# A change to a kernel

A Trainium2 kernel in raw Bass. Each change is traced through the code before it is run; then its result is given, and at the end why.

## The inputs

From the reference program:

~~~python
D_MODEL = 2048
BATCH = 1
SEQ = 256
DEPTH = 1
MIX_WIDTH = D_MODEL
HEAD_DIM = 128
ATTN_WIDTH = MIX_WIDTH // 2
ATTN_HEADS = ATTN_WIDTH // HEAD_DIM
POOL_WIDTH = MIX_WIDTH - ATTN_WIDTH
POOL_WINDOWS = (2, 4, 8, 16)
POOL_GROUPS = len(POOL_WINDOWS)
POOL_GROUP_WIDTH = POOL_WIDTH // POOL_GROUPS
IN_WIDTH = 3 * ATTN_WIDTH + POOL_WIDTH
MOBA_BLOCK = 256
MOBA_TOPK = 3
Q_CHUNK = 64
REL_BUCKETS = 32
REL_MAX_DIST = 1024
D_FF = 256 * ((8 * D_MODEL // 3 + 255) // 256)
CONV_WIDTH = 3
EPS = 1e-6
NEG = -1e30
DEPTH_2 = 2
N_META = 16
GRID_W = 64
EPS_2 = 1e-5
N_EVEN = (DEPTH_2 + 1) // 2
N_ODD = DEPTH_2 // 2
SSD_HEAD_DIM = 64
SSD_WIDTH = D_MODEL
SSD_HEADS = SSD_WIDTH // SSD_HEAD_DIM
SSD_GROUPS = 8
SSD_STATE = 128
SSD_GN = SSD_GROUPS * SSD_STATE
SSD_CONV = 5
SSD_CONV_CH = SSD_WIDTH + 2 * SSD_GN
CHUNK = 128
CONV_WIDTH_2 = D_MODEL
CONV_KERNEL = 31
IN_E = sum(IN_E_SIZES)
OUT_E = SSD_WIDTH + CONV_WIDTH_2
NA_HEAD_DIM = 64
NA_WIDTH = D_MODEL
NA_KH = 8
NA_KW = 16
def setup_inputs(seed=0):
    out = dict(first_inputs(seed))
    for name, value in second_inputs(seed + 1).items():
        if name != "x":
            out[name + "_2"] = value
    return out
def setup_inputs(seed=0):
    import zlib
    import numpy as np
    out = dict(_drawn_inputs(seed))
    spreads = {}
    factors = {'attn_norm_g': 3.832,
     'q_norm_g': 8.0,
     'k_norm_g': 8.0,
     'ffn_norm_g': 3.633,
     'conv_b': 7.642,
     'e_norm_g_2': 3.909,
     'e_conv_b_2': 3.938,
     'e_ssd_norm_g_2': 6.029,
     'e_dw_b_2': 8.0,
     'e_ln_g_2': 8.0,
     'e_ln_b_2': 8.0,
     'o_norm_g_2': 8.0,
     'o_rpb_2': 8.0,
     'final_norm_g_2': 22.183,
     'e_D_2': 64.0}
    for name, (base, spread) in spreads.items():
        noise = np.random.default_rng([zlib.crc32(name.encode()), seed]).standard_normal(out[name].shape)
        drawn = base * np.exp(spread * noise) if base else spread * noise
        out[name] = __import__('jax').numpy.asarray(drawn.astype(out[name].dtype))
    for name, factor in factors.items():
        out[name] = (out[name] * factor).astype(out[name].dtype)
    return out
~~~

## The kernel

This version passes the check below. Parts that the changes do not touch are left out, as marked.

~~~python
from contextlib import ExitStack
import concourse.bass as bass
import numpy as np
from concourse import mybir
P = 128
D = 2048
KT = D // P
META = 16
SEQ = 256
TOK = META + SEQ
HEADS = 8
FF = 5632
FT = FF // P
RING = 4
CW = 8 * P
LEAD = 3
# ... lines 17 to 19 left out
TAPS = 31
# ... lines 21 to 27 left out
ADD, SUB, MUL, MAX = ALU.add, ALU.subtract, ALU.mult, ALU.max
# ... lines 29 to 50 left out
DW = (432, 656)
YSEGS = (((0, 0, 272), (P, 272, 144), (2 * P, 416, 16)), ((0, 0, 128), (0, 128, 256), (0, 384, 272)))
def program(nc, io):
    ctx = ExitStack()
    with ctx:
        base = 16512
        arena = [base]
        def at(name, cols, dtype=F32, offset=None):
            size = 2 if dtype == BF16 else 4
            shape, n = [P, cols], cols * size
            if offset is None:
                offset = arena[0]
                arena[0] += -(-n // 32) * 32
            return nc.alloc_sbuf_tensor_at(name, shape, dtype, offset=offset)
        raw = [at(f"raw{s}", CW) for s in range(RING)]
        whi = [at(f"whi{s}", CW, F32R) for s in range(RING)]
        wlo = [at(f"wlo{s}", CW, F32R) for s in range(RING)]
# ... lines 68 to 70 left out
        Y = arena[0]
# ... lines 72 to 84 left out
        U = arena[0]
# ... lines 86 to 110 left out
        yah = at("yah", KT * TOK, F32R, Y)
        yal = at("yal", KT * TOK, F32R, Y + 17408)
        cx = at("cx", 32 * TOK, F32, Y + 34816)
        zb = at("zb", KT * TOK, F32, Y + 34816)
        uc = at("uc", KT * TOK, F32, Y + 52224)
        ybh = at("ybh", KT * TOK, F32R, Y + 52224)
        ybl = at("ybl", KT * TOK, F32R, Y + 34816)
        w = Y + 69632
# ... lines 119 to 127 left out
        dtr = at("dtr", 3 * 64, F32, U + 1088)
        acsr = at("acsr", 3 * 64, F32, U + 1088 + 768)
        xr = [at(f"xr{n}", 3 * SEQ, F32, w + n * 3072) for n in range(2)]
        cbm = [at(f"cbm{n}", DW[n], F32, w + 6144 + n * 1728) for n in range(2)]
# ... lines 132 to 146 stand in the diff
        mean = at("mean", TOK, F32, w + 7744)
        lacc = at("lacc", TOK, F32, w + 8832)
        lrs = at("lrs", TOK, F32, w + 9920)
        ars = at("ars", TOK, F32, w + 11008)
        lt = at("lt", TOK, F32, w + 12096)
        le = at("le", TOK, F32, w + 13184)
        yt = at("yt", TOK, F32, w + 14272)
        lsq = at("lsq", 2 * TOK, F32, w + 15360)
        oh = at("oh", KT * SEQ, F32R, Y)
        ol = at("ol", KT * SEQ, F32R, Y + 16384)
        n0 = Y + 34816
# ... lines 158 to 168 left out
        nez = at("nez", SEQ, F32, n0 + 18240)
        no = at("no", SEQ, F32, n0 + 19264)
        result = at("result", KT * SEQ, F32, n0 + 20480)
        brows = nc.dram_tensor("bias_rows", (P, HEADS * 384), F32, kind="Internal").ap()
# ... lines 173 to 178 stand in the diff
                sems[name] = ctx.enter_context(nc.semaphore(name))
            return sems[name]
        for s_ in range(RING):
            sem(f"raw_in{s_}")
        def chunk(phase, i, j):
            return i * PHASES[phase][1] + (first(phase, 1) + j)
        def turn(phase, i, j):
            return i * (PHASES[phase][1] // RING) + (first(phase, 1) + j) // RING
# ... lines 187 to 190 left out
        def wait_chunk_done(eng, phase, i, j):
            eng.wait_ge(sem("chunk_done"), chunk(phase, i, j) + (1 + RING))
        def wait_lo(eng, phase, i, j):
            eng.wait_ge(sem("lo_done"), chunk(phase, i, j) + (1 + RING))
        class Chain:
# ... lines 196 to 198 left out
            def begin(self, i=0, per=0, start=0):
                self.i, self.per, self.start, self.k = i, per, start, 0
            def mark(self, ins):
                ins.then_inc(self.sem, 1)
                self.k += 1
            def wait(self, back=0):
                n = self.base + self.k - back
                if self.per:
                    n = self.i * self.per + (n - self.start * self.per)
                self.eng.wait_ge(self.sem, n)
            def link(self, ins):
                self.mark(ins)
                self.wait()
            def end(self, n=1):
                assert self.per in (0, self.k), f"{self.k} steps, not {self.per}"
                self.base += n * self.k
                self.begin()
        def tok(t, k, i, per, off, n, wide=TOK):
            if isinstance(i, int):
                o = (per * i + k) * wide + off
                return t[:, o:o + n]
            return t[:, bass.ds(i * (per * wide) + (k * wide + off), n)]
# ... lines 221 to 225 left out
        def ncol(t, k, i, per, rows=P):
# ... lines 227 to 232 left out
        def _(sp):
# ... lines 234 to 236 left out
            sp.dma_start(raw[0][:, :], io["w_qkvp"][0][:, 0:CW]).then_inc(sem("raw_in0"), 16)
            sp.dma_start(x[:, half:2 * half], io["x_tok"][:, half:2 * half]).then_inc(sem("x_in2"), 16)
            def load(phase, i, j, weights, tiles, k, off, width):
                s = j % RING
                sp.wait_ge(sem("lo_done"), chunk(phase, i, j) + 1)
                n = i * tiles + k
                src = weights[n] if isinstance(n, int) else \
                    weights[bass.ds(n, 1), :, :].rearrange("a p n -> p (a n)")
                sp.dma_start(raw[s][:, 0:width], src[:, off:off + width]).then_inc(sem(f"raw_in{s}"), 16)
# ... lines 246 to 278 left out
            def rpb_row(n):
                src = bass.AP(tensor=io["rpb"].tensor, offset=(4 + n) * P,
                              ap=[[15 * P, 2 * NPAIR], [0, 64], [1, P]])
                sp.dma_start(nrows[:, n].rearrange("h (q n) -> h q n", q=64),
                             src).then_inc(sem("nrows_out"), 16)
# ... lines 284 to 299 left out
            with sp.Fori(0, NPAIR) as i:
                for j in range(4):
                    load("na", i, j, io["w_na"], 4, j // 2, (j % 2) * CW, CW)
                sp.wait_ge(sem("chunk_done"), chunk("na", 0, 0) + RING)
                sp.wait_ge(sem("btr_free"), i * 2 + 2)
                for h in range(2):
                    for half in range(2):
                        rows = nrows[bass.ds(i * 2 + h, 1), 1 - half:7 - half, 63:63 + 64 * (P - 1)]
                        rows = rows.rearrange("a r (q n) -> q (a r) n", n=P - 1)[:, :, 0:64]
                        sp.dma_start(btr[64 * half:64 * half + 64, 384 * h:384 * h + 384].rearrange(
                            "q (r n) -> q r n", r=6), rows).then_inc(sem("btr_in"), 16)
# ... lines 311 to 313 left out
            for n in range(4):
                sp.wait_ge(sem("result_ready"), 4 * (n + 1))
                o = slice(n * 4 * SEQ, (n + 1) * 4 * SEQ)
# ... lines 317 to 319 left out
        def _(pool):
            pool.sem_inc(sem("btr_free"), 2)
            def decay_rows(g, v, dst):
                k, d = divmod(v, 2)
# ... lines 324 to 358 stand in the diff
                for h in range(2):
                    o = slice(384 * h, 384 * h + 384)
                    ins = nc.gpsimd.tensor_tensor(btm[:, o], btr[:, o], cmask[:, :], ADD)
                    ins.then_inc(sem("btr_free"), 1)
        @block.scalar
        def _(act):
# ... lines 365 to 372 left out
            def split(phase, i, j, lead=LEAD):
                s = (j + lead) % RING
                act.wait_ge(sem(f"raw_in{s}"), turn(phase, i, j + lead) * 16 + 16)
                act.wait_ge(sem("chunk_done"), chunk(phase, i, j) + (lead + 1))
                A.copy(whi[s][:, :], raw[s][:, :]).then_inc(sem("hi_done"), 1)
            def evacuated(phase, i, k):
                act.wait_ge(sem("bank_free"), tile(phase, i, k) + 3)
            def square(src, k, n):
                act.wait_ge(sem("acc_done"), n + 1)
                A.activation(sq[:, k * TOK:k * TOK + TOK], src, ACT.Square).then_inc(sem("sq_done"), 1)
# ... lines 383 to 386 left out
            def gate(out, src, func, ready, scale=1.0):
                A.activation(out, src, func, scale=scale).then_inc(sem(ready), 1)
# ... lines 389 to 411 left out
            for j in range(LEAD):
# ... lines 413 to 421 left out
                A.copy(whi[j][:, :], raw[j][:, :]).then_inc(sem("hi_done"), 1)
# ... lines 423 to 484 left out
            A.activation(ea[0:64, 0:1], vcol("a_log", rows=64), ACT.Exp)
            A.activation(dtb[0:64, :], dta[0:64, :], ACT.Exp, scale=-1.0).then_inc(sem("dt_exp"), 1)
            def xbc(i, before):
                split("xbc", i, 0)
                if before:
                    act.wait_ge(sem("c5_ready"), i * 2)
                    gate(tok(cx, -1, i, 2, 0, TOK), c5[1][:, :], ACT.Silu, "cx_ready")
                split("xbc", i, 1)
                split("xbc", i, 2)
                act.wait_ge(sem("c5_ready"), i * 2 + 1)
                gate(tok(cx, 0, i, 2, 0, TOK), c5[0][:, :], ACT.Silu, "cx_ready")
                split("xbc", i, 3)
            table(SILU)
            xbc(0, False)
            with act.Fori(1, 16) as i:
                xbc(i, True)
# ... lines 501 to 507 stand in the diff
                    act.wait_ge(sem("y_done"), i * 4 + (v + 1))
                    for h in range(2):
                        for n, ((rows, o, w_), (t0, _, _)) in enumerate(zip(SEGS[1], YSEGS[1])):
                            ins = A.activation(eb[0:rows, h * DW[1] + o:h * DW[1] + o + w_],
                                               rows_of[v][0:rows, h * TOK + t0:h * TOK + t0 + w_],
                                               ACT.Relu, scale=-1.0,
                                               bias=ncol(acsr, n * 64 + 32 + 2 * k + h, i, 4, rows))
                    ins.then_inc(sem("folded"), 1)
# ... lines 516 to 522 stand in the diff
                             scale=(1.0, -1.0)[d]).then_inc(sem("e_done"), 1)
            def zexp(i, k):
                evacuated("ssd", i, k)
# ... lines 526 to 549 stand in the diff
                    split("glu", i, j)
# ... lines 551 to 565 stand in the diff
            for j in range(4):
                split("outa", 0, j)
            with act.Fori(0, 8) as i:
                for k in range(2):
                    act.wait_ge(sem("ln_diff"), i * 2 + (k + 1))
                    act.wait_ge(sem("ln_acc"), i * 2 + (k + 1))
                    A.activation(lsq[:, k * TOK:k * TOK + TOK], tok(uc, k, i, 2, 0, TOK),
                                 ACT.Square).then_inc(sem("ln_sq"), 1)
            norm(4)
            ch.end()
            def outa(i, splits):
                for j in range(4):
                    if splits:
                        split("outa", i, j)
                    if j in (0, 2):
                        act.wait_ge(sem("lt_ready"), i * 2 + (j // 2 + 1))
                        gate(le[:, :], lt[:, :], ACT.Silu, "le_ready")
# ... lines 583 to 627 left out
        def _(pe):
            T = nc.tensor
            pe.sem_inc(sem("chunk_done"), RING)
# ... lines 631 to 645 left out
            def stream_x(phase, i, j, off=0, n=TOK):
                product(phase, i, j, j // 2, xh, xl, ktiles(j), TOK, off, n, j % 2 == 0, j % 2 == 1)
# ... lines 648 to 722 left out
            stream_x("up", 0, 0, META, SEQ)
            pe.wait_ge(sem("xs_ready"), 16 + 16)
            stream_x("up", 0, 1, META, SEQ)
            pe.wait_ge(sem("acc_done"), 2 + 32)
            norm(1)
            stream_x("up", 0, 2, META, SEQ)
            stream_x("up", 0, 3, META, SEQ)
            with pe.Fori(1, 44) as i:
                for j in range(4):
                    stream_x("up", i, j, META, SEQ)
            with pe.Fori(0, 8) as i:
# ... lines 734 to 736 left out
                    product("down", i, j, j // 6, fh, fl, kts, SEQ, 0, SEQ, j % 6 == 0, j % 6 == 5)
            for j in range(4):
                pe.wait_ge(sem("xs_ready"), 32 + 4 * (j + 1))
                if j == 3:
# ... lines 741 to 749 stand in the diff
                            ident[0:64, 0:64])
# ... lines 751 to 756 stand in the diff
                T.matmul(bank[6][:, 0:TOK], bg[:, 0:P], c_all, start=True, stop=True)
                T.matmul(bank[7][:, 0:TOK], bg[:, P:2 * P], c_all, start=True, stop=True)
                T.matmul(bank[5][0:16, 0:TOK], bg[:, 2 * P:TOK], c_all, start=True, stop=True
                         ).then_inc(sem("cb_done"), 1)
                for k in range(2):
                    for n in range(2):
                        T.transpose(bank[4][:, n * SEQ + k * P:n * SEQ + k * P + P],
# ... lines 764 to 797 stand in the diff
            pe.wait_ge(sem("acc_done"), 2 + 64)
            norm(3)
            pe.wait_ge(sem("ya_ready"), 16)
# ... lines 801 to 807 stand in the diff
                            j % 2 == 1)
            outa(0)
            pe.wait_ge(sem("ln_acc"), 2 + 16)
            T.matmul(bank[2][:, 0:TOK], ones[:, :], lacc[:, :], start=True,
                     stop=True).then_inc(sem("ss_done"), 1)
            with pe.Fori(1, 8) as i:
                outa(i)
            with pe.Fori(0, 8) as i:
# ... lines 816 to 887 left out
        def _(dve):
            V = nc.vector
            ch = Chain(dve, "vector_steps")
            dve.sem_inc(sem("lo_done"), RING)
            dve.sem_inc(sem("bank_free"), 2)
            dve.sem_inc(sem("acc_done"), 2)
            dve.sem_inc(sem("ln_acc"), 2)
            dve.sem_inc(sem("btm_free"), 1)
            def split(phase, i, j, lead=LEAD):
                s = (j + lead) % RING
                dve.wait_ge(sem("hi_done"), chunk(phase, i, j) + (lead + 1))
                V.tensor_tensor(wlo[s][:, :], raw[s][:, :], whi[s][:, :].bitcast(F32),
                                SUB).then_inc(sem("lo_done"), 1)
# ... lines 901 to 907 left out
            def both(src, hi_, lo_, gain):
                ch.link(V.tensor_scalar(hi_, src, gain, None, MUL))
                return V.scalar_tensor_tensor(out=lo_, in0=src, scalar=gain, in1=hi_.bitcast(F32),
                                              op0=MUL, op1=SUB)
# ... lines 912 to 914 left out
            def add_square(k, n):
                dve.wait_ge(sem("sq_done"), n + 1)
                dve.wait_ge(sem("acc_done"), n + 2)
                V.tensor_tensor(acc[:, :], acc[:, :], sq[:, k * TOK:k * TOK + TOK],
                                ADD).then_inc(sem("acc_done"), 1)
# ... lines 920 to 924 left out
            def norm(n, out, e, src=None, temp=acc):
                dve.wait_ge(sem("ss_done"), n + 1)
                V.tensor_scalar(nv[:, :], bank[2][:, 0:TOK], 1.0 / D, e, MUL,
                                ADD).then_inc(sem("nv_ready"), 1)
# ... lines 929 to 934 left out
            for half in range(2):
                dve.wait_ge(sem(("x_in", "x_in2")[half]), 16)
                with dve.Fori(4 * half, 4 * half + 4) as i:
                    for k in range(2):
                        dve.wait_ge(sem("xh_ready"), i * 2 + (k + 1))
                        V.scalar_tensor_tensor(out=tok(xl, k, i, 2, 0, TOK), in0=tok(x, k, i, 2, 0, TOK),
                                               scalar=vcol("g_attn", k, i, 2),
                                               in1=tok(xh, k, i, 2, 0, TOK).bitcast(F32),
                                               op0=MUL, op1=SUB).then_inc(sem("xs_ready"), 1)
                        add_square(k, i * 2 + k)
                for s in ((0,), (1, 2))[half]:
                    dve.wait_ge(sem("hi_done"), s + 1)
                    V.tensor_tensor(wlo[s][:, :], raw[s][:, :], whi[s][:, :].bitcast(F32),
                                    SUB).then_inc(sem("lo_done"), 1)
# ... lines 949 to 981 left out
            def qkv(i, attn):
# ... lines 983 to 998 left out
                V.tensor_scalar(vq[:, :], bank[2][:, :], 1.0 / P, EPS1, MUL,
                                ADD).then_inc(sem("vq_ready"), 1)
# ... lines 1001 to 1028 left out
            def mix(g, src, shift):
                w_ = 2 << g
                for k in range(2):
# ... lines 1032 to 1035 left out
                    ins = V.scalar_tensor_tensor(out=praw[:, m:m + SEQ], in0=src[:, t:t + SEQ],
# ... lines 1037 to 1048 left out
            for n in range(8):
                dve.wait_ge(sem("pool_mm"), n + 1)
                src, o = pbank("pool", n)[:, 0:SEQ], slice((8 + n) * SEQ, (9 + n) * SEQ)
                gain = vcol("pool_scale", n)
                ch.link(V.tensor_scalar(fh[:, o], src, gain, None, MUL))
                V.scalar_tensor_tensor(out=fl[:, o], in0=src, scalar=gain, in1=fh[:, o].bitcast(F32),
                                       op0=MUL, op1=SUB).then_inc(sem("bank_free"), 1)
            dve.wait_ge(sem("bank_free"), tile("pool", 0, 7) + 3)
            for n in range(8):
                dve.sem_inc(sem("y_ready"), 1)
# ... lines 1059 to 1100 left out
            with dve.Fori(0, 44) as i:
# ... lines 1102 to 1112 left out
                both_of(cg[:, :], tok(fh, 0, i, 1, 0, SEQ, SEQ),
                        tok(fl, 0, i, 1, 0, SEQ, SEQ)).then_inc(sem("f_ready"), 1)
# ... lines 1115 to 1141 left out
            V.tensor_tensor(acs[32:64, :], dta[32:64, :], acs[32:64, :],
                            SUB).then_inc(sem("acs_ready"), 1)
            for n in range(2):
                ch.mark(V.memset(pad5[n][:, 0:2], 0.0))
                ch.link(V.memset(pad5[n][:, TOK + 2:TOK + 4], 0.0))
            ch.end()
            def conv5(i, k):
                split("xbc", i, 2 * k)
                split("xbc", i, 2 * k + 1)
                scaled("xbc", i, 2 * k + 1, k, pad5[k][:, 2:TOK + 2], rs[0])
                def c(n):
                    return vcol("conv5", 6 * k + n, i, 12)
                if not isinstance(i, int):
                    dve.wait_ge(sem("cx_ready"), i * 2 + (k - 1))
                ch.link(V.tensor_scalar(c5[k][:, :], pad5[k][:, 0:TOK], c(0), c(5), MUL, ADD))
                for n in range(1, 5):
                    ins = V.scalar_tensor_tensor(out=c5[k][:, :], in0=pad5[k][:, n:n + TOK],
                                                 scalar=c(n), in1=c5[k][:, :], op0=MUL, op1=ADD)
# ... lines 1160 to 1198 stand in the diff
                    for n, ((rows, o, w_), (t0, _, _)) in enumerate(zip(SEGS[d], YSEGS[d])):
                        m0 = 0 if d == 0 else (3 - n) * P
                        ins = V.tensor_tensor(cbm[d][0:rows, o:o + w_],
                                              bank[(6, 7, 5)[n]][0:rows, t0:t0 + w_],
                                              tri[0:rows, m0:m0 + w_], MUL)
                ch.link(ins)
            def turned(i):
                dve.wait_ge(sem("y_done"), i * 4 + 2)
                for d in range(2):
                    dt_ = dtr[:, 96 * d + 12 * i:96 * d + 12 * i + 12] if isinstance(i, int) else \
                        dtr[:, bass.ds(i * 12 + 96 * d, 12)]
                    dt_ = dt_.rearrange("p (h n) -> p n h", n=3)
                    for k in range(2):
                        V.tensor_tensor(
                            xr[d][0:16, 2 * SEQ + k * P:2 * SEQ + k * P + P].rearrange("p (h c) -> p h c", h=2),
                            bank[6 + k][0:16, TOK:TOK + P].rearrange("p (h c) -> p h c", h=2),
                            dt_[0:16, 2, 2 * k:2 * k + 2].unsqueeze(2).to_broadcast([16, 2, 64]), MUL)
                    V.tensor_tensor(
                        xr[d][:, 0:2 * SEQ].rearrange("p (n h c) -> p n h c", n=2, h=4),
# ... lines 1218 to 1292 stand in the diff
                                                  MUL, ADD)
                        elif n == 1:
# ... lines 1295 to 1319 stand in the diff
            ch.end()
            for j in range(1, 4):
                split("outa", 0, j)
            with dve.Fori(0, 8) as i:
                for k in range(2):
                    uct = tok(uc, k, i, 2, 0, TOK)
                    V.tensor_tensor(uct, uct, mean[:, :], SUB).then_inc(sem("ln_diff"), 1)
                for k in range(2):
                    dve.wait_ge(sem("ln_sq"), i * 2 + (k + 1))
                    dve.wait_ge(sem("ln_acc"), i * 2 + (k + 2))
                    V.tensor_tensor(lacc[:, :], lacc[:, :], lsq[:, k * TOK:k * TOK + TOK],
                                    ADD).then_inc(sem("ln_acc"), 1)
            norm(4, lrs, EPS2)
            ch.end()
            def outa(i, splits):
                for k in range(2):
                    if splits:
                        split("outa", i, 2 * k)
                    uct, zbt = tok(uc, k, i, 2, 0, TOK), tok(zb, k, i, 2, 0, TOK)
                    ch.link(V.scalar_tensor_tensor(out=lt[:, :], in0=uct, scalar=vcol("ln_g", k, i, 2),
                                                   in1=lrs[:, :], op0=MUL, op1=MUL))
                    V.tensor_scalar(lt[:, :], lt[:, :], vcol("ln_b", k, i, 2), None,
                                    ADD).then_inc(sem("lt_ready"), 1)
                    if splits:
                        split("outa", i, 2 * k + 1)
                    wait_chunk_done(dve, "outa", i, 2 * k + 1)
                    freed("outa", i, k, V.tensor_tensor(yt[:, :], pbank("outa", k)[:, 0:TOK],
                                                        ars[:, :], MUL))
# ... lines 1348 to 1352 left out
                    both_of(lt[:, :], tok(ybh, k, i, 2, 0, TOK),
                            tok(ybl, k, i, 2, 0, TOK)).then_inc(sem("yb_ready"), 1)
# ... lines 1355 to 1366 left out
            def nsoft_in(i, u):
# ... lines 1368 to 1373 left out
                ins = V.tensor_tensor(nsc[b_][:, META:TOK], bank[3 + b_][:, META:TOK],
# ... lines 1375 to 1468 left out
def _layout(i):
# ... lines 1470 to 1476 left out
    c31 = _cols(np.concatenate([i["e_dw_w_2"][0], i["e_dw_b_2"]], axis=0))
# ... lines 1478 to 1492 left out
    z_b, v_, g_ = (at_dt + 64 + D * k for k in range(3))
    w_dt = np.concatenate([e_in[:, at_dt:at_dt + 64], np.zeros((D, 64), f)], axis=1)
    glu = [_tiles(e_in[:, o:o + D]) for o in (g_, v_, z_b)]
    glu = np.stack(glu, axis=1).reshape(-1, P, D)
# ... lines 1497 to 1529 left out
def kernel(**inputs):
# ... lines 1531 to 1535 left out
    io = {k: nc.dram_tensor(k, a.shape, mybir.dt.from_np(a.dtype), kind="ExternalInput").ap()
          for k, a in arrays.items()}
    io["out"] = nc.dram_tensor("out", (P, KT * SEQ), F32, kind="ExternalOutput").ap()
# ... lines 1539 to 1542 left out
~~~

## The check

Each version is built for the chip and then run in the instruction-level simulator with its race detector on. The run must end, and the outputs must be finite and agree with the reference within bounds. A version can fail by a data race, a semaphore race, a deadlock, NaN or inf, wrong values, a read of memory that it has not written, or a refusal by the build. The simulator fills memory that was never written with NaN and refuses most reads of bytes that still belong to an earlier tile.

## Change 1, to the kernel above

~~~diff
--- before.py
+++ after.py
@@ -132,15 +132,15 @@
         ef = at("ef", 2 * DW[0], F32, w + 10496)
         eb = at("eb", 2 * DW[1], F32, w + 13952)
         ez = at("ez", TOK, F32, w + 19200)
-        nst_ = at("nst_", 12, F32, w + 20288)
         za, bg = [nv, nt], rs[1]
         xs = [at(f"xs{n}", TOK, F32, U + 2624 + n * 1088) for n in range(2)]
+        efa = [ef, at("ef_a", 2 * DW[0], F32, Y + 8 * TOK * 4)]
+        efb = [ef, at("ef_b", 2 * DW[0], F32, Y + 34816 + 24 * TOK * 4)]
         bca = [at(f"bca{v}", 2 * TOK, F32, Y + 17408 + (8 + 2 * v) * TOK * 4) for v in range(4)]
         bcb = [at(f"bcb{v}", 2 * TOK, F32, Y + 34816 + (0, 2, 4, 16)[v] * TOK * 4) for v in range(4)]
         gt = at("gt", TOK, F32, w)
         vt2 = at("vt2", TOK, F32, w + 1088)
         zt = at("zt", TOK, F32, w + 2176)
-        eg = at("eg", TOK, F32, w + 3264)
         c31 = at("c31", TOK, F32, w + 4352)
         u31 = at("u31", TOK + 30, F32, w + 5440)
         lsum = at("lsum", TOK, F32, w + 6656)
@@ -173,6 +173,8 @@
         arows = nc.dram_tensor("decay_rows", (64, TOK), F32, kind="Internal").ap()
         nrows = nc.dram_tensor("rpb_rows", (2 * NPAIR, 7, 64 * P), F32, kind="Internal").ap()
         bank = [ctx.enter_context(nc.psum_tensor(f"bank{n}", [P, 512], F32)) for n in range(8)]
+        tapped, peg, pez, psum_l = ([bank[3][:, 0:TOK], bank[4][:, 0:TOK]], bank[5][:, 0:TOK],
+                                    bank[6][:, 0:TOK], bank[7][:, 0:TOK])
         sems = {}
         def sem(name):
             if name not in sems:
@@ -324,35 +326,52 @@
                 row = arows[32 * d + 4 * g + 2 * k:32 * d + 4 * g + 2 * k + 2, :]
                 row = row.rearrange("h n -> (h n)").unsqueeze(0).to_broadcast([P, 2 * TOK])
                 nc.gpsimd.dma_start(dst[v][:, :], row).then_inc(sem(f"bc_in{v}"), 16)
-            def clamp(i, v, rows_of):
+            def clamp(i, v):
+                rows_of, e_ = ((bca, efa), (bcb, efb))[i // 4]
                 pool.wait_ge(sem(f"bc_in{v}"), i * 16 + 16)
-                pool.wait_ge(sem("y_done"), i * 4 + (v + 1))
-                pool.wait_ge(sem("nst_ready"), i + 1)
+                if i:
+                    pool.wait_ge(sem("y_done"), i * 4 + (v - 1))
                 for h in range(2):
                     for n, ((rows, o, w_), (t0, _, _)) in enumerate(zip(SEGS[0], YSEGS[0])):
+                        c = n * 64 + 4 * i + v + h
                         ins = nc.gpsimd.tensor_scalar(
-                            ef[0:rows, h * DW[0] + o:h * DW[0] + o + w_],
+                            e_[v // 2][0:rows, h * DW[0] + o:h * DW[0] + o + w_],
                             rows_of[v][0:rows, h * TOK + t0:h * TOK + t0 + w_],
-                            nst_[0:rows, n * 4 + v + h:n * 4 + v + h + 1], 0.0, ADD, ALU.min)
+                            acsr[0:rows, c:c + 1], 0.0, SUB, ALU.min)
                 ins.then_inc(sem("clamped"), 1)
-            def group(i, here, there):
-                for v in (0, 2):
-                    clamp(i, v, here)
-                    pool.wait_ge(sem("clamped"), i * 2 + (v // 2 + 1))
-                    decay_rows(i + 1, v, there)
-                    pool.wait_ge(sem("folded"), i * 2 + (v // 2 + 1))
-                    decay_rows(i + 1, v + 1, there)
             pool.wait_ge(sem("acs_ready"), 1)
             nc.gpsimd.dma_start(arows[:, :], acs[0:64, :]).then_inc(sem("acs_out"), 16)
             pool.wait_ge(sem("acs_out"), 16)
             for v in range(4):
                 decay_rows(0, v, bca)
-            for i in range(7):
+            pool.wait_ge(sem("dtr_ready"), 1)
+            for i in range(8):
+                there = bca if i < 3 else bcb
                 if i == 3:
                     pool.wait_ge(sem("ya_ready"), 6)
-                group(i, bca if i < 4 else bcb, bca if i < 3 else bcb)
-            clamp(7, 0, bcb)
-            clamp(7, 2, bcb)
+                    pool.wait_ge(sem("efb_ready"), 1)
+                clamp(i, 0)
+                if i < 7:
+                    pool.wait_ge(sem("clamped"), 2 * i + 1)
+                    decay_rows(i + 1, 0, there)
+                if i:
+                    pool.wait_ge(sem("folded"), 2 * i)
+                    decay_rows(i, 3, bca if i < 4 else bcb)
+                clamp(i, 2)
+                if i < 7:
+                    pool.wait_ge(sem("clamped"), 2 * i + 2)
+                    decay_rows(i + 1, 2, there)
+                    pool.wait_ge(sem("folded"), 2 * i + 1)
+                    decay_rows(i + 1, 1, there)
+            def split(phase, i, j, lead=LEAD):
+                s = (j + lead) % RING
+                pool.wait_ge(sem("hi_done"), chunk(phase, i, j) + (lead + 1))
+                nc.gpsimd.tensor_tensor(wlo[s][:, :], raw[s][:, :], whi[s][:, :].bitcast(F32),
+                                        SUB).then_inc(sem("lo_done"), 1)
+            pool.wait_ge(sem("lo_done"), chunk("glu", 0, 0) + (LEAD + RING))
+            with pool.Fori(0, 8) as i:
+                for j in range(12):
+                    split("glu", i, j)
             with pool.Fori(0, NPAIR) as i:
                 pool.wait_ge(sem("btr_in"), i * 64 + 64)
                 pool.wait_ge(sem("btm_free"), i + 1)
@@ -501,7 +520,7 @@
             act.wait_ge(sem("c5_ready"), 32)
             gate(tok(cx, 31, 0, 2, 0, TOK), c5[1][:, :], ACT.Silu, "cx_ready")
             table(EXP_TANH)
-            def decay(i, v, rows_of):
+            def decay(i, v, rows_of, e_of):
                 k, d = divmod(v, 2)
                 if d:
                     act.wait_ge(sem(f"bc_in{v}"), i * 16 + 16)
@@ -516,7 +535,7 @@
                     act.wait_ge(sem("folded"), i * 2 + (k + 1))
                 else:
                     act.wait_ge(sem("clamped"), i * 2 + (k + 1))
-                e_ = (ef, eb)[d][:, :].rearrange("p (h n) -> p h n", h=2)
+                e_ = (e_of[k], eb)[d][:, :].rearrange("p (h n) -> p h n", h=2)
                 wide = SEGS[d][2][1]
                 A.activation(e_[:, :, 0:wide], e_[:, :, 0:wide], ACT.Exp, scale=(1.0, -1.0)[d])
                 A.activation(e_[0:16, :, wide:DW[d]], e_[0:16, :, wide:DW[d]], ACT.Exp,
@@ -526,24 +545,27 @@
                 gate(ez[:, :], za[k][:, :], ACT.Tanh, "ez_ready", 0.5)
             def ysquare(i, k):
                 act.wait_ge(sem("y1_ready"), i * 2 + (k + 1))
-                square(za[k][:, :], k, i * 2 + (16 * 3 + k))
-            def group(i, rows_of):
+                square(za[k % 2][:, :], k % 2, i * 2 + (16 * 3 + k))
+            def group(i, rows_of, e_of, before=True):
+                decay(i, 0, rows_of, e_of)
                 split("ssd", i, 0)
-                decay(i, 0, rows_of)
+                decay(i, 1, rows_of, e_of)
                 split("ssd", i, 1)
-                decay(i, 1, rows_of)
+                decay(i, 2, rows_of, e_of)
+                split("ssd", i, 2)
+                if before:
+                    ysquare(i, -1)
                 zexp(i, 0)
-                split("ssd", i, 2)
-                decay(i, 2, rows_of)
+                decay(i, 3, rows_of, e_of)
                 ysquare(i, 0)
                 split("ssd", i, 3)
-                decay(i, 3, rows_of)
                 zexp(i, 1)
-                ysquare(i, 1)
-            with act.Fori(0, 4) as i:
-                group(i, bca)
+            group(0, bca, efa, False)
+            with act.Fori(1, 4) as i:
+                group(i, bca, efa)
             with act.Fori(4, 8) as i:
-                group(i, bcb)
+                group(i, bcb, efb)
+            ysquare(8, -1)
             table(SIGMOID)
             def glu(i, before):
                 for j in range(12):
@@ -551,15 +573,15 @@
                     m, jj = divmod(j, 6)
                     if jj == 3:
                         evacuated("glu", i, 3 * m)
-                        gate(eg[:, :], gt[:, :], ACT.Sigmoid, "eg_ready")
+                        gate(peg, gt[:, :], ACT.Sigmoid, "eg_ready")
                     if jj == 1 and (m or before):
                         evacuated("glu", i, 3 * m - 1)
-                        gate(le[:, :], zt[:, :], ACT.Sigmoid, "ezb_ready")
+                        gate(pez, zt[:, :], ACT.Sigmoid, "ezb_ready")
             glu(0, False)
             with act.Fori(1, 8) as i:
                 glu(i, True)
             evacuated("glu", 7, 5)
-            gate(le[:, :], zt[:, :], ACT.Sigmoid, "ezb_ready")
+            gate(pez, zt[:, :], ACT.Sigmoid, "ezb_ready")
             table(EXP_LN)
             norm(3)
             ch.end()
@@ -741,9 +763,9 @@
                     pe.wait_ge(sem("acc_done"), 2 + 48)
                     norm(2)
                 product("dt", 0, j, 0, xh, xl, ktiles(j, 4, 16, 4), TOK, 0, TOK, j == 0, j == 3)
-            with pe.Fori(0, 16) as i:
-                for j in range(4):
-                    stream_x("xbc", i, j)
+            pe.sem_inc(sem("y_done"), 2)
+            for j in range(4):
+                stream_x("xbc", 0, j)
             pe.wait_ge(sem("acs_ready"), 1)
             for n in range(3):
                 T.transpose(bank[3][0:BK[n], 64 * n:64 * n + 64], dtx[0:64, n * P:n * P + BK[n]],
@@ -751,6 +773,9 @@
                 ins = T.transpose(bank[4][0:BK[n], 64 * n:64 * n + 64], acs[0:64, n * P:n * P + BK[n]],
                                   ident[0:64, 0:64])
             ins.then_inc(sem("dt_turned"), 1)
+            with pe.Fori(1, 16) as i:
+                for j in range(4):
+                    stream_x("xbc", i, j)
             def similarity(i):
                 pe.wait_ge(sem("staged"), i + 1)
                 c_all = tok(cx, 24, i, 1, 0, TOK)
@@ -764,34 +789,38 @@
                                     xs[k][:, n * P:n * P + P], ident[:, :])
                     ins = T.transpose(bank[6 + k][0:16, TOK:TOK + P], xs[k][:, 2 * P:TOK], ident[:, :])
                 ins.then_inc(sem("xt_done"), 1)
-            def outputs(i, v):
+            def outputs(i, v, e_of):
                 pe.wait_ge(sem("m_ready"), i * 4 + (v + 2))
                 k, d = divmod(v, 2)
                 for h in range(2):
                     for n, (t0, o, w_) in enumerate(YSEGS[d]):
                         c = n * SEQ + k * P + 64 * h
                         ins = T.matmul(bank[2 + k][64 * h:64 * h + 64, t0:t0 + w_], xr[d][:, c:c + 64],
-                                       (ef, eb)[d][:, h * DW[d] + o:h * DW[d] + o + w_],
+                                       (e_of[k], eb)[d][:, h * DW[d] + o:h * DW[d] + o + w_],
                                        start=d == 0 and n == 0, stop=d == 1 and n == 2)
                 ins.then_inc(sem("y_done"), 1)
-            def group(i, more):
-                stream_x("ssd", i, 0)
-                stream_x("ssd", i, 1)
+            def group(i, e_of, more=True):
                 pe.wait_ge(sem("xr_ready"), i * 2 + 1)
-                outputs(i, 0)
+                outputs(i, 0, e_of)
                 stream_x("ssd", i, 2)
                 pe.wait_ge(sem("xr_ready"), i * 2 + 2)
-                outputs(i, 1)
+                outputs(i, 1, e_of)
                 if more:
                     similarity(i + 1)
-                outputs(i, 2)
+                outputs(i, 2, e_of)
                 stream_x("ssd", i, 3)
-                outputs(i, 3)
-            pe.sem_inc(sem("y_done"), 2)
+                outputs(i, 3, e_of)
+                if more:
+                    stream_x("ssd", i, 4)
+                    stream_x("ssd", i, 5)
             similarity(0)
-            with pe.Fori(0, 7) as i:
-                group(i, True)
-            group(7, False)
+            stream_x("ssd", 0, 0)
+            stream_x("ssd", 0, 1)
+            with pe.Fori(0, 4) as i:
+                group(i, efa)
+            with pe.Fori(4, 7) as i:
+                group(i, efb)
+            group(7, efb, False)
             with pe.Fori(0, 8) as i:
                 for j in range(12):
                     stream_x("glu", i, j)
@@ -801,7 +830,7 @@
             def outa(i):
                 for j in range(4):
                     if j == 2 and isinstance(i, int):
-                        pe.wait_ge(sem("lsum_ready"), 16)
+                        pe.wait_ge(sem("lsum_ready"), 1)
                         T.matmul(bank[3][:, 0:TOK], ones[:, :], lsum[:, :], start=True,
                                  stop=True).then_inc(sem("mean_done"), 1)
                     product("outa", i, j, j // 2, yah, yal, ktiles(j), TOK, 0, TOK, j % 2 == 0,
@@ -1160,39 +1189,33 @@
                     if n < 4:
                         ch.link(ins)
                 ins.then_inc(sem("c5_ready"), 1)
+            for e_ in efa:
+                for h in range(2):
+                    ch.mark(V.memset(e_[:, h * DW[0] + 416:h * DW[0] + 432], 0.0))
+            for h in range(2):
+                ch.mark(V.memset(eb[:, h * DW[1] + 384:h * DW[1] + 656], 0.0))
             conv5(0, 0)
             conv5(0, 1)
-            ch.end()
-            with dve.Fori(1, 16) as i:
+            dve.wait_ge(sem("dt_turned"), 1)
+            by_head = dtr[:, :].rearrange("p (g n) -> p n g", n=3)
+            ch.link(V.memset(acsr[:, P:P + 64], 0.0))
+            V.tensor_copy(by_head[:, 0:2, :], bank[3][:, 0:P].rearrange("p (n g) -> p n g", n=2))
+            V.tensor_copy(by_head[0:16, 2, :], bank[3][0:16, P:P + 64])
+            V.tensor_copy(acsr[:, 0:P], bank[4][:, 0:P])
+            V.tensor_copy(acsr[0:16, P:P + 64], bank[4][0:16, P:P + 64]).then_inc(sem("dtr_ready"), 1)
+            dve.wait_ge(sem("dtr_ready"), 1)
+            ch.end()
+            dve.sem_inc(sem("m_ready"), 1)
+            with dve.Fori(1, 15) as i:
                 ch.begin(i, 8, 1)
                 conv5(i, 0)
                 conv5(i, 1)
-            ch.end(15)
-            dve.wait_ge(sem("cx_ready"), 32)
-            dve.wait_ge(sem("dt_turned"), 1)
-            by_head = dtr[:, :].rearrange("p (g n) -> p n g", n=3)
-            V.tensor_copy(by_head[:, 0:2, :], bank[3][:, 0:P].rearrange("p (n g) -> p n g", n=2))
-            V.tensor_copy(by_head[0:16, 2, :], bank[3][0:16, P:P + 64])
-            ch.link(V.memset(acsr[:, P:P + 64], 0.0))
-            ch.mark(V.tensor_copy(acsr[:, 0:P], bank[4][:, 0:P]))
-            ch.mark(V.tensor_copy(acsr[0:16, P:P + 64], bank[4][0:16, P:P + 64]))
-            for d in range(2):
-                ch.mark(V.memset(xr[d][:, 2 * SEQ:3 * SEQ], 0.0))
-            for h in range(2):
-                ch.mark(V.memset(ef[:, h * DW[0] + 416:h * DW[0] + 432], 0.0))
-                ch.mark(V.memset(eb[:, h * DW[1] + 384:h * DW[1] + 656], 0.0))
-            ch.wait()
-            ch.end()
-            dve.sem_inc(sem("m_ready"), 1)
-            def staged(i):
+            ch.end(14)
+            def staged(i, tiles=32):
+                dve.wait_ge(sem("cx_ready"), tiles)
                 V.tensor_copy(bg[:, :], tok(cx, 16, i, 1, 0, TOK))
                 V.tensor_copy(xs[0][:, :], tok(cx, 0, i, 2, 0, TOK))
                 V.tensor_copy(xs[1][:, :], tok(cx, 1, i, 2, 0, TOK)).then_inc(sem("staged"), 1)
-            def shifts(i):
-                src = acsr[:, :].rearrange("p (n d g) -> p n d g", n=3, d=2)
-                g_ = slice(4 * i, 4 * i + 4) if isinstance(i, int) else bass.ds(i * 4, 4)
-                V.tensor_scalar(nst_[:, :].rearrange("p (n g) -> p n g", n=3), src[:, :, 0, g_], -1.0, None,
-                                MUL).then_inc(sem("nst_ready"), 1)
             def masked(i):
                 dve.wait_ge(sem("xt_done"), i + 1)
                 for d in range(2):
@@ -1218,75 +1241,90 @@
                         bank[4][:, :].rearrange("p (n h c) -> p n h c", n=2, h=4),
                         dt_[:, 0:2, :].unsqueeze(3).to_broadcast([P, 2, 4, 64]),
                         MUL).then_inc(sem("xr_ready"), 1)
-            def weights(i, v):
+            def weights(i, v, e_of):
                 k, d = divmod(v, 2)
                 dve.wait_ge(sem("e_done"), i * 4 + (v + 1))
-                e_ = (ef, eb)[d][:, :].rearrange("p (h n) -> p h n", h=2)
+                e_ = (e_of[k], eb)[d][:, :].rearrange("p (h n) -> p h n", h=2)
                 for rows, o, w_ in SEGS[d]:
                     s_ = cbm[d][0:rows, o:o + w_].unsqueeze(1).to_broadcast([rows, 2, w_])
                     ins = V.tensor_tensor(e_[0:rows, :, o:o + w_], e_[0:rows, :, o:o + w_], s_, MUL)
                 ins.then_inc(sem("m_ready"), 1)
             def gated(i, k):
+                m = k % 2
                 dve.wait_ge(sem("ez_ready"), i * 2 + (k + 1))
-                ch.link(V.scalar_tensor_tensor(out=za[k][:, :], in0=ez[:, :], scalar=1.0,
-                                               in1=za[k][:, :], op0=ADD, op1=MUL))
+                ch.link(V.scalar_tensor_tensor(out=za[m][:, :], in0=ez[:, :], scalar=1.0,
+                                               in1=za[m][:, :], op0=ADD, op1=MUL))
                 dve.wait_ge(sem("y_done"), i * 4 + (2 * k + 4))
                 ch.link(V.scalar_tensor_tensor(out=ez[:, :], in0=tok(cx, k, i, 2, 0, TOK),
                                                scalar=vcol("d_skip", k, i, 2),
-                                               in1=bank[2 + k][:, 0:TOK], op0=MUL, op1=ADD))
-                V.scalar_tensor_tensor(out=za[k][:, :], in0=ez[:, :], scalar=0.5, in1=za[k][:, :],
+                                               in1=bank[2 + m][:, 0:TOK], op0=MUL, op1=ADD))
+                V.scalar_tensor_tensor(out=za[m][:, :], in0=ez[:, :], scalar=0.5, in1=za[m][:, :],
                                        op0=MUL, op1=MUL).then_inc(sem("y1_ready"), 1)
                 dve.wait_ge(sem("y1_ready"), i * 2 + (k + 1))
-                both(za[k][:, :], tok(yah, k, i, 2, 0, TOK), tok(yal, k, i, 2, 0, TOK),
+                both(za[m][:, :], tok(yah, k, i, 2, 0, TOK), tok(yal, k, i, 2, 0, TOK),
                      vcol("g_ssd", k, i, 2)).then_inc(sem("ya_ready"), 1)
                 dve.wait_ge(sem("ya_ready"), i * 2 + (k + 1))
-                add_square(k, i * 2 + (16 * 3 + k))
-            def group(i, more):
+                add_square(m, i * 2 + (16 * 3 + k))
+            def group(i, e_of, before=True, more=True):
+                masked(i)
+                weights(i, 0, e_of)
+                turned(i)
                 split("ssd", i, 0)
-                masked(i)
-                weights(i, 0)
-                turned(i)
+                if before:
+                    gated(i, -1)
                 split("ssd", i, 1)
-                weights(i, 1)
+                weights(i, 1, e_of)
                 if more:
                     staged(i + 1)
                 scaled("ssd", i, 1, 0, za[0][:, :], rs[0])
+                weights(i, 2, e_of)
                 split("ssd", i, 2)
-                weights(i, 2)
                 gated(i, 0)
-                if more:
-                    shifts(i + 1)
                 split("ssd", i, 3)
-                weights(i, 3)
+                weights(i, 3, e_of)
                 scaled("ssd", i, 3, 1, za[1][:, :], rs[0])
-                gated(i, 1)
-            staged(0)
-            shifts(0)
-            with dve.Fori(0, 7) as i:
-                ch.begin(i, 7)
-                group(i, True)
-            ch.end(7)
-            group(7, False)
+            staged(0, 25)
+            conv5(15, 0)
+            conv5(15, 1)
+            dve.wait_ge(sem("c5_ready"), 32)
+            for d in range(2):
+                ch.mark(V.memset(xr[d][:, 2 * SEQ:3 * SEQ], 0.0))
+            ch.wait()
+            ch.end()
+            group(0, efa, before=False)
+            ch.end()
+            with dve.Fori(1, 3) as i:
+                ch.begin(i, 7, 1)
+                group(i, efa)
+            ch.end(2)
+            group(3, efa)
+            for h in range(2):
+                ch.link(V.memset(efb[1][:, h * DW[0] + 416:h * DW[0] + 432], 0.0))
+            dve.sem_inc(sem("efb_ready"), 1)
+            ch.end()
+            with dve.Fori(4, 7) as i:
+                ch.begin(i, 7, 4)
+                group(i, efb)
+            ch.end(3)
+            group(7, efb, more=False)
+            gated(8, -1)
             ch.end()
             ch.mark(V.memset(u31[:, 0:15], 0.0))
             ch.mark(V.memset(u31[:, TOK + 15:TOK + 30], 0.0))
             ch.mark(V.memset(lacc[:, :], 0.0))
-            ch.link(V.memset(lsum[:, :], 0.0))
+            ch.link(V.memset(psum_l, 0.0))
             ch.end()
             with dve.Fori(0, 8) as i:
-                ch.begin(i, 2 * (1 + TAPS + 1 + 1))
+                ch.begin(i, 2 * (1 + TAPS + 1 + 1 + 1))
                 for m in range(2):
-                    split("glu", i, 6 * m)
-                    split("glu", i, 6 * m + 1)
                     scaled("glu", i, 6 * m + 1, 3 * m, gt[:, :], rs[0])
-                    split("glu", i, 6 * m + 2)
-                    split("glu", i, 6 * m + 3)
                     scaled("glu", i, 6 * m + 3, 3 * m + 1, vt2[:, :], rs[0])
                     dve.wait_ge(sem("eg_ready"), i * 2 + (m + 1))
-                    ch.link(V.tensor_tensor(u31[:, 15:TOK + 15], vt2[:, :], eg[:, :], MUL))
+                    ch.link(V.tensor_tensor(u31[:, 15:TOK + 15], vt2[:, :], peg, MUL))
                     uct = tok(uc, m, i, 2, 0, TOK)
                     def tap(n):
-                        out = uct if n % 2 == 0 else c31[:, :]
+                        acc_ = tapped[n % 2]
+                        out = c31[:, :] if n == TAPS - 2 else acc_
                         src, c = u31[:, n:n + TOK], vcol("conv31", 32 * m + n, i, 64)
                         if n == 0:
                             ins = V.tensor_scalar(out, src, c, vcol("conv31", 32 * m + TAPS, i, 64),
@@ -1295,25 +1333,23 @@
                             ins = V.tensor_scalar(out, src, c, None, MUL)
                         else:
                             ch.wait(back=1)
-                            ins = V.scalar_tensor_tensor(out=out, in0=src, scalar=c, in1=out, op0=MUL,
+                            ins = V.scalar_tensor_tensor(out=out, in0=src, scalar=c, in1=acc_, op0=MUL,
                                                          op1=ADD)
                         ch.mark(ins)
-                    for n in range(8):
+                    for n in range(16):
                         tap(n)
-                    split("glu", i, 6 * m + 4)
-                    for n in range(8, 16):
-                        tap(n)
-                    split("glu", i, 6 * m + 5)
                     scaled("glu", i, 6 * m + 5, 3 * m + 2, zt[:, :], rs[0])
                     for n in range(16, TAPS):
                         tap(n)
                     ch.wait()
-                    ch.link(V.tensor_tensor(uct, uct, c31[:, :], ADD))
-                    V.tensor_tensor(lsum[:, :], lsum[:, :], uct, ADD).then_inc(sem("lsum_ready"), 1)
+                    ch.link(V.tensor_tensor(uct, tapped[0], c31[:, :], ADD))
+                    ch.link(V.tensor_tensor(psum_l, psum_l, uct, ADD))
                     dve.wait_ge(sem("ezb_ready"), i * 2 + (m + 1))
-                    ch.link(V.tensor_tensor(tok(zb, m, i, 2, 0, TOK), zt[:, :], le[:, :], MUL))
+                    ch.link(V.tensor_tensor(tok(zb, m, i, 2, 0, TOK), zt[:, :], pez, MUL))
             ch.end(8)
+            V.tensor_copy(lsum[:, :], psum_l).then_inc(sem("lsum_ready"), 1)
             norm(3, ars, EPS2)
+            dve.wait_ge(sem("lo_done"), chunk("outa", 0, 0) + (LEAD + RING))
             split("outa", 0, 0)
             dve.wait_ge(sem("mean_done"), 1)
             ch.link(V.tensor_scalar(mean[:, :], bank[3][:, 0:TOK], 1.0 / D, None, MUL))
~~~

### Trace

1. The hunks in order.
 - Allocation: `nst_` and `eg` go. `efa = [ef, ef_a]` with `ef_a` at Y+8704, and `efb = [ef, ef_b]` with `ef_b` at Y+34816+26112 = Y+60928. Each is 2*432*4 = 3456 bytes.
 - PSUM names: `tapped` = banks 3 and 4, `peg` = bank 5, `pez` = bank 6, `psum_l` = bank 7.
 - Pool: `clamp` reads `acsr` directly; new row-load order; new `split` for the 96 glu chunks.
 - Scalar: `decay` takes `e_of`; `ysquare` is shifted by one; the gates write PSUM.
 - PE: transposes move after xbc group 0; `y_done` is seeded earlier; ssd chunks 0 and 1 of the next group move to the end of a group; `lsum_ready` is awaited at 1.
 - Vector: memsets move early; `dtr`/`acsr` are copied between conv5(0) and the loop; groups are rearranged; glu splits are removed; taps go to PSUM.

2. Space of `ef_a`. Bytes Y+8704..12160. `yah` runs from Y, 1088 bytes a tile, so `ef_a` covers `yah` tiles 8 to 11.2. `yah` tile 8 is written by group 4's gated(4,0), tile 7 by gated(4,-1). `efa` is used in groups 0..3. The last `ef_a` reader is outputs(3,2) and outputs(3,3) uses `eb`; gated(4,0) waits `y_done >= 20`, after y_done(3,2). Closed. `bca[v]` sits at Y+17408+8704.., that is `yal` tiles 8..15, and is not overlapped by `ef_a`.

3. Space of `ef_b`. Y+60928..64384 against `cx` at Y+34816: tiles 24 to 27.2, that is C of groups 0..3. C tile 24+i is read by similarity(i), the last in this range being similarity(3) on PE in group 2. The memset of `efb[1]` is on Vector after group(3), which passed `xt_done` >= 4 in masked(3), later than similarity(3)'s matmuls on PE. Tile 27 is partly covered, and similarity(3) reads it. Closed. Pool waits `efb_ready >= 1` at i=3 before clamp(3,0), which writes `ef` through `efa`. Is this a deadlock? `efb_ready` is incremented by Vector after group(3), and group(3) needs `e_done` for (3,0), which needs `clamped >= 7`, which comes from clamp(3,0).

4. Exact order on Pool for i=3: `if i == 3: pool.wait_ge(sem("ya_ready"), 6); pool.wait_ge(sem("efb_ready"), 1)`, then `clamp(i, 0)`. The loop `for i in range(8)` is unrolled, so this is program order on Pool. At that point Pool has issued clamps (0..2, 0 and 2), which gives `clamped` = 6.

5. Vector side: `group(3, efa)` precedes `dve.sem_inc(sem("efb_ready"), 1)` in program order. group(3) runs masked(3), then weights(3,0), which waits `e_done >= 3*4+1 = 13`. The 13th `e_done` is from decay(3,0) on Scalar: d=0, k=0, so `act.wait_ge(sem("clamped"), i * 2 + (k + 1))` = 7. Are there other `clamped` increments? Only `ins.then_inc(sem("clamped"), 1)` in Pool's `clamp`, one per call; the seventh is clamp(3,0). Nothing printed seeds `clamped` or `efb_ready`. Could the Vector's sequencer run `sem_inc` ahead? It is a sequencer instruction in the same stream, after `dve.wait_ge(e_done, 13)`; the stream is blocked at that wait. So Pool waits for Vector, Vector for Scalar, Scalar for Pool.

6. Could `e_done` exceed the supposed count? decay marks it once per call: `.then_inc(sem("e_done"), 1)` ends the second activation. Four per group give 12 after groups 0..2; the 13th needs decay(3,0). Lines 524 to 549 show no seed. The left-out lines of the program cannot be read, but the counts `i * 4 + (v + 1)` in the unchanged `e_done` wait mean a base of zero: with a seed, weights(0,0) would not wait for its own decay. The same holds for `clamped`, since `i * 2 + (k + 1)` needs exactly clamp's own increments.

7. Is `efb_ready` raised anywhere else? It is a new name, absent from the text before the change, so its only increment is the one after group(3). The cycle stands on the printed lines.

8. Does anything fail earlier? Startup: Vector's conv5(0) then waits `dt_turned >= 1`. PE issues the transposes after stream_x("xbc",0,0..3); these need the splits of conv5(0), which Vector issued before. `acs_ready` is raised earlier. Closed. Banks 3 and 4 against xbc's banks: the bank map of `pbank` is left out, but the two phases' `scaled` use was beside these transposes before only at the end. `tile` waits show `bank_free` + 3, a two-bank rotation; banks 3 and 4 are named separately for the transposes. Undecided by the printed lines but likely banks 0 and 1.

9. The early memsets of `ef`, `ef_a` and `eb`: `ef` lies at w+10496..13952, `eb` at w+13952..19200. `ef_a` is in `yah`'s space, whose earlier occupant in the ffn phase is left out; the xbc phase comes after `xs_ready` for its norm. conv5's `pad5` and `c5` positions are left out.

10. Pool clamps: `acsr` at rows n=2 for 0:16; `c = n*64 + 4*i + v + h`, v in {0, 2}. For i=0, v=2, h=1: column 3. Old `nst_` took d=0 columns, `n*64 + 4*i + v + h`, the same. `rows - acsr` equals `rows + (-acsr)`; `tensor_scalar` SUB then min with 0 matches. `dtr_ready >= 1` is awaited before it. clamp(i,0) for i=1 waits `y_done >= 3`: the seed of 2 plus outputs(0,0). For clamp(1,0) writing `ef` this frees the buffer. clamp(1,2) waits 5: seed plus (0,0),(0,1),(0,2), frees `ef_a`. Closed.

11. Bootstrapping of group 0 and the `folded` chain. Pool: clamp(0,0), row (1,0) into `bca[0]`, clamp(0,2), row (1,2), wait `folded >= 1`, row (1,1). Scalar decay(0,1) waits `bc_in1 >= 16` and `y_done >= 2` (seeded). It folds, giving `folded` = 1. Group 1: clamp(1,0), `folded >= 2` from decay(0,3), which waits `y_done >= 4`: seed, (0,0), (0,1). PE's outputs(0,1) needs `m_ready >= 3`: seed 1, weights (0,0), (0,1). Vector issues both before gated(0,0). Closed, so groups 0 to 2 proceed.

12. Groups 0..2 end. Vector's gated(i,-1) for i=1 needs `ez_ready >= 2` from zexp(0,1), the last act of Scalar's group 0, and `y_done >= 6`. PE's outputs(0,3) needs `m_ready >= 5`, weights(0,3), issued by Vector before. `scaled("ssd", i, 3, 1, ...)` precedes it. Closed.

13. `ya_ready >= 6` for the other half of Pool's wait: gated increments run (0,0),(0,1 as 1,-1),(1,0),(2,-1),(2,0),(3,-1). The sixth is gated(3,-1), placed in Vector's group(3) after weights(3,0). weights(3,0) waits `e_done >= 13`, hence clamp(3,0). So does the `ya_ready` wait also come too late? If this name's increment count is one per gated call, `.then_inc(sem("ya_ready"), 1)`, then 6 is reached only in group 3 after weights(3,0): a second cycle through the same point. Previously gated(2,1), the sixth, ended group 2, and the wait at i=3 was reachable. So both waits close the same loop independently.

14. Later places: glu banks 3 to 7 are each touched by Vector and Scalar on semaphores; `psum_l` feeds `V.tensor_tensor(psum_l, psum_l, uct, ADD)`, with one PSUM input. `lsum` is copied after a linked add. These are never reached.

15. Weighing. The cycle at Pool's i=3 is certain on every schedule: Pool holds at `ya_ready >= 6` and `efb_ready >= 1` before clamp(3,0); Scalar's decay(3,0) needs `clamped >= 7`; Vector's weights(3,0) needs `e_done >= 13` and precedes both increments. Open placements in left-out lines are only possible faults. The forecast is a hang in group 3 of the ssd phase.

Verdict before the run: it deadlocks (chance of passing: 4 in 100).

### Result

The version deadlocked.

~~~text
DeadlockException: Deadlock detected!
simulate(): machine quiescent with 18 timeline(s) still parked — deadlock:
  core 0 I-1045: parked on SemWait { wait: SyncWait { sync_type: semaphore, id: 129, ant_name: Some("ya_ready"), wait_mode: sem_ge_imm, wait_value: Some(6), wait_reg: None }, receive_overhead_ns: 8 }
  core 0 I-1853: parked on SemWait { wait: SyncWait { sync_type: semaphore, id: 126, ant_name: Some("clamped"), wait_mode: sem_ge_reg, wait_value: None, wait_reg: Some("Activation_tmp_1850") }, receive_overhead_ns: 8 }
  core 0 I-7572: parked on SemWait { wait: SyncWait { sync_type: semaphore, id: 154, ant_name: Some("e_done"), wait_mode: sem_ge_imm, wait_value: Some(13), wait_reg: None }, receive_overhead_ns: 7 }
[cut]
~~~

## Trying a fix

Steps 5 and 13 found both cycles. The Pool is parked on `ya_ready` at 6, Scalar on `clamped` and Vector on `e_done` at 13. The repair puts each wait directly before what it guards: the `bcb` loads, and group 4's clamps into `efb`.

~~~diff
--- before.py
+++ after.py
@@ -348,8 +348,9 @@
             for i in range(8):
                 there = bca if i < 3 else bcb
+                if i == 4:
+                    pool.wait_ge(sem("efb_ready"), 1)
+                clamp(i, 0)
                 if i == 3:
                     pool.wait_ge(sem("ya_ready"), 6)
-                    pool.wait_ge(sem("efb_ready"), 1)
-                clamp(i, 0)
                 if i < 7:
                     pool.wait_ge(sem("clamped"), 2 * i + 1)
~~~

clamp(3,0) now releases `e_done` 13, and the sixth `ya_ready` comes in gated(3,-1) before its `add_square`, so it needs no clamp(3,2). `efb_ready` follows group(3), whose rows and clamps are all issued before i=4. Tiles 0 to 5 of `cx` are still read before `bcb` overwrites them. The edit adds no bytes or increments; the remaining risk is the glu phase, with its Pool splits and PSUM taps, which the hang hid. Chance of passing: 80 in 100.

The patched version passed the check.

The run confirms that the hang is gone and that the glu phase which it hid passes this check; the patched version was not run on a chip. The patch cures the fault. The try's "group 4's clamps into `efb`" is too wide: the `efb[1]` memsets touch what `clamp(4, 2)` writes, while `clamp(4, 0)` writes `ef`. So `clamp(4, 0)` gives up its overlap with the end of group 3. The two moved waits were not tested apart.

## Why change 1 failed

A wait may not stand before the work from which its own count follows: the rule comes from the code's counts. Before the change `gated(2, 1)` ended group 2 and gave the sixth `ya_ready`, so Pool could wait for it ahead of group 3, and no `efb_ready` existed. A chip would hang too: the Trainium skill's hang-debugging page lists unsatisfiable semaphore waits as a cause.

The trace in hindsight. The forecast was right, and steps 5 and 13 hold. The message settles that no left-out seed lifts `ya_ready` to 6 or `e_done` to 13. It could not show `efb_ready`, queued behind the first wait; that one rests on the count.

Step 14 is false: "glu banks 3 to 7 are each touched by Vector and Scalar". Only banks 5 and 6 are; in the printed glu code, banks 3, 4 and 7 are Vector's alone. Its "never reached" held for the failing version; the patched version reaches those places and passes.

Step 8 guessed "likely banks 0 and 1", and step 9 left earlier occupants open; both rested on left-out lines.

To carry over. When a producer's last step is deferred into the next group, recount each fixed wait on its semaphore. For such a wait, and for every wait that is added or moved, check that the increment reaching that count does not itself depend on what the waiter issues after it.
